# A change to a kernel

A Trainium2 kernel in Tile for eight cores. Each change is traced through the code before it is run; then its result is given, and at the end why.

## The inputs

From the reference program:

~~~python
D_MODEL = 1024
BATCH = 1
SEQ = 1024
DEPTH = 2
CHUNK = 64
Q_BLOCK = 128
MLA_HEADS = 8
MLA_NOPE = 64
MLA_ROPE = 32
MLA_V = 64
Q_LORA = 384
KV_LORA = 256
ROPE_THETA = 10000.0
SB_HEADS = 8
SB_DIM = 64
C_HEADS = 16
C_DIM = 64
LEFT_CHUNKS = 8
BAND = (LEFT_CHUNKS + 1) * CHUNK
REL_CLIP = 256
D_FF = -(-8 * D_MODEL // (3 * 256)) * 256
EVEN_IN = Q_LORA + KV_LORA + MLA_ROPE + 3 * SB_HEADS * SB_DIM
MIX_EVEN = MLA_HEADS * MLA_V + SB_HEADS * SB_DIM
MIX_ODD = C_HEADS * C_DIM
N_EVEN = (DEPTH + 1) // 2
N_ODD = DEPTH // 2
RMS_EPS = 1e-6
kernel_name = "hybrid_mla_stickbreak_chunkband_encoder"
_drawn_inputs = setup_float32
def setup_float32(seed: int = 0) -> dict:
    key = jax.random.key(0)
    ks = jax.random.split(key, 17)
    f32 = jnp.float32
    def nrm(k, shape, fan_in):
        return jax.random.normal(k, shape, f32) * (fan_in ** -0.5)
    def gain(k, shape):
        return 1.0 + 0.05 * jax.random.normal(k, shape, f32)
    return {
        "x": jax.random.normal(ks[0], (BATCH, SEQ, D_MODEL), f32),
        "ev_w_in": nrm(ks[1], (N_EVEN, D_MODEL, EVEN_IN), D_MODEL),
        "ev_g_cq": gain(ks[2], (N_EVEN, Q_LORA)),
        "ev_w_uq": nrm(ks[3], (N_EVEN, Q_LORA, MLA_HEADS * (MLA_NOPE + MLA_ROPE)), Q_LORA),
        "ev_g_ckv": gain(ks[4], (N_EVEN, KV_LORA)),
        "ev_w_ukv": nrm(ks[5], (N_EVEN, KV_LORA, MLA_HEADS * (MLA_NOPE + MLA_V)), KV_LORA),
        "ev_w_out": nrm(ks[6], (N_EVEN, MIX_EVEN, D_MODEL), MIX_EVEN),
        "od_w_qkv": nrm(ks[7], (N_ODD, D_MODEL, 3 * MIX_ODD), D_MODEL),
        "od_rel_bias": 0.1 * jax.random.normal(ks[8], (N_ODD, C_HEADS, 2 * REL_CLIP + 1), f32),
        "od_w_out": nrm(ks[9], (N_ODD, MIX_ODD, D_MODEL), MIX_ODD),
        "g_mix": gain(ks[10], (DEPTH, D_MODEL)),
        "g_ffn": gain(ks[11], (DEPTH, D_MODEL)),
        "w_gate": nrm(ks[12], (DEPTH, D_MODEL, D_FF), D_MODEL),
        "w_up": nrm(ks[13], (DEPTH, D_MODEL, D_FF), D_MODEL),
        "w_down": nrm(ks[14], (DEPTH, D_FF, D_MODEL), D_FF),
        "g_final": gain(ks[15], (D_MODEL,)),
    }
def setup_float32(seed=0):
    import zlib
    import numpy as np
    out = dict(_drawn_inputs(seed))
    spreads = {}
    factors = {'ev_g_cq': 8.0, 'ev_g_ckv': 8.0, 'od_rel_bias': 31.517, 'g_ffn': 5.368}
    for name, (base, spread) in spreads.items():
        noise = np.random.default_rng([zlib.crc32(name.encode()), seed]).standard_normal(out[name].shape)
        drawn = base * np.exp(spread * noise) if base else spread * noise
        out[name] = __import__('jax').numpy.asarray(drawn.astype(out[name].dtype))
    for name, factor in factors.items():
        out[name] = (out[name] * factor).astype(out[name].dtype)
    return out
def setup_inputs():
    return {k: jnp.asarray(v).astype(jnp.bfloat16) for k, v in setup_float32(0).items()}
~~~

## The kernel

This version passes the check below.

~~~python
from contextlib import ExitStack
import numpy as np
import ml_dtypes
import concourse.bass as bass
import concourse.tile as tile
from concourse import mybir
F32, BF, FH = mybir.dt.float32, mybir.dt.bfloat16, mybir.dt.float16
ACT = mybir.ActivationFunctionType
OP = mybir.AluOpType
AX = mybir.AxisListType
T, D, DFF = 1024, 1024, 2816
EPS = 1e-6
ALL8 = ("core_a", "core_b", "hbm")
GROUPS = [list(range(8))]
NEG = -1e30
A2A = "R P S F -> S P R F"
PIECES = ((0, 512), (512, 256), (768, 256))
NU = 11
RING = 19
RING2 = 6
def input_shard_spec():
    return {
        "ev_w_uq": (None, None, ALL8),
        "ev_w_ukv": (None, None, ALL8),
        "od_rel_bias": (None, ALL8, None),
        "x": (None, ALL8, None),
    }
def kernel(tc, ins, outs):
    nc = tc.nc
    pe, dve, act, pool, sp = nc.tensor, nc.vector, nc.scalar, nc.gpsimd, nc.sync
    pid = nc.partition_id()
    p = np.arange(128)
    ident = np.eye(128)
    ntri = -(p[:, None] >= p[None, :]).astype(np.float64)
    nones = -np.ones((128, 128))
    smask = np.where(p[:, None] >= p[None, :], NEG, 0.0)
    cm0 = np.zeros((128, 128))
    cm0[0] = np.where(p < 64, NEG, 0.0)
    cm1 = np.zeros((128, 128))
    cm1[0] = (p >= 64).astype(np.float64)
    anti = ident[::-1]
    cb_np = np.concatenate([ident, ntri, nones, smask, cm0, cm1, anti], 1).astype(ml_dtypes.bfloat16)
    cbd = nc.inline_tensor(np.ascontiguousarray(cb_np), name="cst_bf")
    chd = nc.inline_tensor(ident.astype(np.float16), name="cst_fh")
    inv = 10000.0 ** (-np.arange(0, 32, 2, dtype=np.float64) / 32)
    ang = np.arange(T)[:, None] * inv[None, :]
    c, s = np.cos(ang), np.sin(ang)
    rk = nc.inline_tensor(np.concatenate([c, c, -s, s], 1).astype(np.float32), name="cst_ropek")
    sa = 96.0 ** -0.5
    rq = nc.inline_tensor(np.ascontiguousarray(np.concatenate([c, c, -s, s], 1).T * sa).astype(np.float32), name="cst_ropeq")
    bm = np.zeros((2, 128, 128))
    bm[0] = np.where((p[:, None] < 64) & (p[None, :] >= 64), NEG, 0.0)
    bm[1] = np.where((p[:, None] >= 64) & (p[None, :] < 64), NEG, 0.0)
    bmd = nc.inline_tensor(np.concatenate([bm[1], bm[0]], 1).astype(np.float32), name="cst_band")
    x = ins["x"][0]
    w_in = ins["ev_w_in"][0].rearrange("(o p) f -> p o f", p=128)
    wqs = ins["od_w_qkv"][0].rearrange("(o p) f -> p o f", p=128)
    SYNC, NOSYNC = mybir.DependencyClass.Sync, mybir.DependencyClass.NoSync
    def after(ins_, first, kind=NOSYNC):
        tc.add_manual_dep(ins_.ins, first.ins.name, mybir.DependencyInfo(kind, mybir.DependencyReason.DATA), reason="order")
    def gathers(outs_, srcs):
        sends = []
        with tc.collective(replica_groups=GROUPS, shared_outs=outs_, sems=len(outs_)) as cc:
            for out, src, sem in zip(outs_, srcs, cc.sems):
                inc = cc.remote_dma_broadcast_einops(out, src, remote_sem=sem, repeat="R p f -> S p R f")
                sends.append((sem, inc, cc.last_trigger))
            for out, (sem, inc, _) in zip(outs_, sends):
                cc.wait_inc(sem, inc, acquire=[out])
        return [t for _, _, t in sends]
    def swap(out, src):
        with tc.collective(replica_groups=GROUPS, shared_outs=[out], sems=1) as cc:
            (sem,) = cc.sems
            inc = cc.remote_dma_broadcast_einops(out, src, remote_sem=sem, rearrange=A2A)
            cc.wait_inc(sem, inc, acquire=[out])
            return cc.last_trigger
    def gather(out, src):
        return gathers([out], [src])[0]
    with (
        tc.sbuf_pool(name="const", bufs=1) as cst,
        tc.sbuf_pool(name="wring", bufs=RING) as ring,
        tc.sbuf_pool(name="persist", bufs=1) as per,
        tc.sbuf_pool(name="work", bufs=2) as wkB,
        tc.sbuf_pool(name="small", bufs=4) as sm,
        ExitStack() as phase,
        ExitStack() as banks,
        ExitStack() as order,
    ):
        A = phase.enter_context(tc.sbuf_pool(name="A", bufs=1))
        wk = phase.enter_context(tc.sbuf_pool(name="wkA", bufs=2))
        rings = [ring]
        n_units = [0]
        ps = [None]
        def psum(name):
            banks.close()
            ps[0] = banks.enter_context(tc.psum_pool(name=name, bufs=1, reuse_waits="tile"))
        def bank(tag, bufs, dt=F32, n=512):
            return ps[0].tile([128, n], dt, name=tag, tag=tag, bufs=bufs)
        def mm(name="mm"):
            return bank("mm", 4)
        def acc(name="acc"):
            return bank("acc", 2)
        def tp(dt, name="tp"):
            return bank("tp", 2, dt, 1024)
        psum("ps_a")
        def unit(name):
            n_units[0] += 1
            second = (n_units[0] - 1) % (RING + RING2) >= RING
            return rings[second].tile([128, 2048], BF, name=name, tag="unit")
        LNEXP, SILU = "natural_log_exp_and_others", "silu_and_others"
        def table(name, last=None):
            order.close()
            ld = act.preload_act_table_set(name)
            if last is not None:
                after(ld, last)
            order.enter_context(tc.issue_after(ld.ins))
        table(LNEXP)
        zero = cst.tile([128, 128], BF, name="zero")
        dve.memset(zero[:], 0.0)
        def tiles(ap):
            return ap.rearrange("p (r f) -> p r f", f=128)
        def warm(n, m, last=None):
            for _ in range(n):
                w = pe.matmul(tiles(m[:]), zero[:], zero[:].unsqueeze(1).to_broadcast([128, 4, 128]), start=True, stop=True)
                if last is not None:
                    after(w, last)
        xo = A.tile([128, D], BF, name="xo")
        sp.dma_start(out=xo[:], in_=x[:, :])
        cb = cst.tile([128, 7, 128], BF, name="cb")
        idh = cst.tile([128, 128], FH, name="idh")
        sp.dma_start(out=idh[:], in_=chd[:, :])
        ws = A.tile([128, 8, 192], FH, name="ws")
        ws_raw = ws[:].bitcast(BF)
        for i in range(3):
            sp.dma_start(out=ws_raw[:, :, i * 64:(i + 1) * 64], in_=w_in[:, :, bass.ds(pid * 64 + (672 + 512 * i), 64)])
        gm = cst.tile([128, 4, 8], BF, name="gm")
        sp.dma_start(out=gm[:, 0, :], in_=ins["g_mix"][0].rearrange("(o p) -> p o", p=128))
        wl = A.tile([128, 8, 704], FH, name="wl")
        wl_raw = wl[:].bitcast(BF)[:, :, 0:672]
        for i in range(4):
            sp.dma_start(out=wl_raw[:, 2 * i:2 * i + 2, :], in_=w_in[:, 2 * i:2 * i + 2, 0:672])
        rko = cst.tile([128, 64], F32, name="rko")
        sp.dma_start(out=rko[:], in_=rk[bass.ds(pid * 128, 128), :])
        held = []
        def fetch(out, src):
            d = sp.dma_start(out=out, in_=src)
            for h in held:
                after(d, h, SYNC)
            if holds and n_units[0] >= holds[0][0]:
                held[:] = [holds.pop(0)[1]]
        holds = []
        def load_rows(w, n):
            r = []
            for j in range(n):
                u = unit("u_rows")
                fetch(u[:].rearrange("p (o f) -> p o f", o=2), w[j * 256:(j + 1) * 256, :].rearrange("(o p) f -> p o f", p=128))
                r.append(u[:].rearrange("p (o f) -> p o f", o=2))
            return r
        def load_gu(l):
            for j in range(NU):
                pr = []
                for w in (ins["w_gate"][l], ins["w_up"][l]):
                    u = unit("u_gu")
                    v = u[:].rearrange("p (o f) -> p o f", o=8)
                    fetch(v, w[:, j * 256:(j + 1) * 256].rearrange("(o p) f -> p o f", p=128))
                    pr.append(v)
                yield pr
        def load_dn(l):
            w = ins["w_down"][l].rearrange("(o p) f -> p o f", p=128)
            for p, (lo, wd) in enumerate(PIECES):
                c = 2048 // wd
                for k in range(0, 2 * NU, c):
                    n = min(c, 2 * NU - k)
                    u = unit("u_dn")
                    v = u[:].rearrange("p (o f) -> p o f", o=c)
                    fetch(v[:, 0:n, :], w[:, k:k + n, lo:lo + wd])
                    yield p, k, n, v
        epst = cst.tile([128, 1], F32, name="epst")
        dve.memset(epst[:], EPS)
        last_act = [None]
        def sumsq(src, ss):
            junk = wkB.tile([128, D], BF, name="junk", bufs=1)
            act.activation(out=junk[:, 0:src.shape[1]], in_=src, func=ACT.Square, accum_out=ss)
        def rstd(ss, n, name, scale=None, keep=False):
            v = sm.tile([128, 1], F32, name="v_" + name)
            act.activation(out=v[:], in_=ss, func=ACT.Ln, scale=1.0 / n if scale is None else scale, bias=epst[:])
            r = (cst if keep else sm).tile([128, 1], F32, name="r_" + name)
            last_act[0] = act.activation(out=r[:], in_=v[:], func=ACT.Exp, scale=-0.5)
            return r
        warm(9, bank("ov", 1))
        ss = sm.tile([128, 2], F32, name="ss_x")
        sumsq(xo[:, 0:512], ss[:, 0:1])
        junk2 = wkB.tile([128, 512], BF, name="junk2", bufs=1)
        dve.tensor_tensor_reduce(out=junk2[:], in0=xo[:, 512:1024], in1=xo[:, 512:1024], scale=1.0, scalar=0.0, op0=OP.mult, op1=OP.add, accum_out=ss[:, 1:2])
        s1 = sm.tile([128, 1], F32, name="s1_x")
        dve.tensor_tensor(out=s1[:], in0=ss[:, 0:1], in1=ss[:, 1:2], op=OP.add)
        r0 = rstd(s1[:], D, "x", keep=True)
        uo = A.tile([128, D], FH, name="uo")
        uoT = A.tile([128, 8, 128], FH, name="uoT")
        for half in range(2):
            pt = tp(FH)
            ptv = pt[:].rearrange("p (o f) -> p o f", o=8)
            sl = slice(half * 512, half * 512 + 512)
            dve.tensor_scalar(out=uo[:, sl], in0=xo[:, sl], scalar1=r0[:], scalar2=None, op0=OP.mult)
            for o in range(4 * half, 4 * half + 4):
                pe.transpose(ptv[:, o, :], uo[:, o * 128:(o + 1) * 128], idh[:])
            (act.copy if half else dve.tensor_copy)(out=uoT[:, 4 * half:4 * half + 4, :], in_=ptv[:, 4 * half:4 * half + 4, :])
        xA = A.tile([128, 8, 1024], FH, name="xA")
        trig = gather(xA[:], uoT[:].rearrange("p o f -> p (o f)"))
        def late(out, in_):
            after(sp.dma_start(out=out, in_=in_), trig, SYNC)
        idb, ntri_t, nones_t, smask_t, cm0_t, cm1_t, anti_t = [cb[:, i, :] for i in range(7)]
        late(out=cb[:], in_=cbd[:, :].rearrange("p (a b) -> p a b", a=7))
        gcq = cst.tile([128, 3], BF, name="gcq")
        late(out=gcq[:], in_=ins["ev_g_cq"][0].rearrange("(o p) -> p o", p=128))
        gckv = cst.tile([128, 2], BF, name="gckv")
        late(out=gckv[:], in_=ins["ev_g_ckv"][0].rearrange("(o p) -> p o", p=128))
        wuq_raw = cst.tile([128, 3, 96], BF, name="wuq_raw")
        late(out=wuq_raw[:], in_=ins["ev_w_uq"][0].rearrange("(o p) f -> p o f", p=128))
        wukv_raw = cst.tile([128, 2, 128], BF, name="wukv_raw")
        late(out=wukv_raw[:], in_=ins["ev_w_ukv"][0].rearrange("(o p) f -> p o f", p=128))
        rqt = A.tile([128, T], F32, name="rqt")
        late(out=rqt[64:128, :], in_=rq[:, :])
        for i, g in enumerate((ins["g_mix"][1], ins["g_ffn"][0], ins["g_ffn"][1])):
            late(out=gm[:, 1 + i, :], in_=g.rearrange("(o p) -> p o", p=128))
        xv = xA[:].rearrange("p r (o f) -> p r o f", o=8)
        for o in range(8):
            dve.tensor_scalar(out=ws[:, o, :], in0=ws_raw[:, o, :], scalar1=gm[:, 0, o:o + 1], scalar2=None, op0=OP.mult)
        for o in range(8):
            dve.tensor_scalar(out=wl[:, o, 0:672], in0=wl_raw[:, o, :], scalar1=gm[:, 0, o:o + 1], scalar2=None, op0=OP.mult)
            pool.tensor_copy(out=wl[:, o, 672:688], in_=wl[:, o, 656:672])
            pool.tensor_copy(out=wl[:, o, 688:704], in_=wl[:, o, 640:656])
        idf = cst.tile([128, 128], F32, name="idf")
        dve.tensor_copy(out=idf[:], in_=idh[:])
        msg = A.tile([128, 768], FH, name="msg")
        la, lb = bank("zs", 5), bank("zs", 5)
        for o in range(8):
            pe.matmul(la[:, 0:384], uoT[:, o, :], wl[:, o, 0:384], start=o == 0, stop=o == 7)
            mlat = pe.matmul(lb[:, 0:320], uoT[:, o, :], wl[:, o, 384:704], start=o == 0, stop=o == 7)
        warm(8, bank("ov", 1), mlat)
        lat = A.tile([128, 768], FH, name="lat")
        pool.memset(lat[:, 640:704], 0.0)
        def latent(src, n, out, name):
            ss = sm.tile([128, 1], F32, name="ss_" + name)
            sumsq(src, ss[:])
            r = rstd(ss[:], n, name)
            dve.tensor_scalar(out=out, in0=src, scalar1=r[:], scalar2=None, op0=OP.mult)
        latent(la[:, 0:384], 384, lat[:, 0:384], "q")
        latent(lb[:, 0:256], 256, lat[:, 384:640], "k")
        t1 = sm.tile([128, 32], F32, name="t1")
        t2 = sm.tile([128, 32], F32, name="t2")
        dve.tensor_tensor(out=t1[:], in0=lb[:, 256:288], in1=rko[:, 0:32], op=OP.mult)
        dve.tensor_tensor(out=t2[:], in0=lb[:, 288:320], in1=rko[:, 32:64], op=OP.mult)
        dve.tensor_tensor(out=lat[:, 704:736], in0=t1[:], in1=t2[:], op=OP.add)
        dve.tensor_copy(out=lat[:, 736:768], in_=lat[:, 704:736])
        pt = tp(FH)
        for o in range(6):
            pe.transpose(pt[:, o * 128:(o + 1) * 128], lat[:, o * 128:(o + 1) * 128], idh[:])
        dve.tensor_copy(out=msg[:, 0:384], in_=pt[:, 0:384])
        act.copy(out=msg[:, 384:768], in_=pt[:, 384:768])
        mA = A.tile([128, 8, 768], FH, name="mA")
        held.append(gather(mA[:], msg[:]))
        latv = mA[:].rearrange("p r (o f) -> p r o f", o=6)
        rbx = cst.tile([2, 768], BF, name="rbx")
        sp.dma_start(out=rbx[:, 0:513], in_=ins["od_rel_bias"][0])
        dve.tensor_copy(out=rbx[:, 513:768], in_=rbx[:, 512:513].to_broadcast([2, 255]))
        rbd = nc.dram_tensor("rb_ext", [2, 768], BF)
        sp.dma_start(out=rbd[:, :], in_=rbx[:])
        wo0 = []
        for j in range(4):
            u = unit("u_rows")
            v = u[:].rearrange("p (o f) -> p o f", o=2)
            for b in range(2):
                fetch(v[b * 64:b * 64 + 64], ins["ev_w_out"][0][b * 512 + j * 128:b * 512 + j * 128 + 128, :].rearrange("(o p) f -> p o f", p=64))
            wo0.append(v)
        qb = A.tile([128, T], FH, name="qb")
        kb = A.tile([128, T], FH, name="kb")
        pool.memset(qb[64:128, :], 0.0)
        pool.memset(kb[64:128, :], 0.0)
        vb = A.tile([128, 8, 64], FH, name="vb")
        def stick_qk(ch):
            m = bank("zs", 5)
            for o in range(8):
                pe.matmul(m[:], ws[:, o, 0:128], xv[:, ch * 4:ch * 4 + 4, o, :], start=o == 0, stop=o == 7)
            sl = slice(ch * 512, ch * 512 + 512)
            act.mul(out=qb[0:64, sl], in_=m[0:64, :], mul=0.125)
            dve.tensor_copy(out=kb[0:64, sl], in_=m[64:128, :])
        def stick_v():
            m = bank("zs", 5)
            for t in range(8):
                for o in range(8):
                    pe.matmul(m[:, t * 64:(t + 1) * 64], xv[:, t, o, :], ws[:, o, 128:192], start=o == 0, stop=o == 7)
            dve.tensor_copy(out=vb[:], in_=m[:].rearrange("p (t f) -> p t f", t=8))
        wtile, sps = {}, {}
        def stick(ch, kt, fill=0):
            end = ch * 512 + 512
            qs = max(ch * 512, kt * 128)
            n = end - qs
            z = bank("zs", 5)
            diag = kt >= 4 * ch
            zm = pe.matmul(z[:, 0:n], kb[:, kt * 128:(kt + 1) * 128], qb[:, qs:end], start=True, stop=not diag)
            if diag:
                zm = pe.matmul(z[:, 0:128], idb, smask_t, start=False, stop=True)
            if fill:
                warm(fill, bank("ov", 1), zm)
            e = wk.tile([128, 512], F32, name="e", bufs=4)
            act.activation(out=e[:, 0:n], in_=z[:, 0:n], func=ACT.Exp)
            act.activation(out=e[:, 0:n], in_=e[:, 0:n], func=ACT.Ln, bias=1.0)
            spt = wk.tile([128, 512], BF, name="spt", bufs=9)
            dve.scalar_tensor_tensor(out=spt[:, 0:n], in0=e[:, 0:n], scalar=80.0, in1=z[:, 0:n], op0=OP.min, op1=OP.max)
            later = [v for (c2, _), v in sps.items() if c2 == ch]
            pe.matmul(z[:, 0:n], ntri_t, spt[:, 0:n], start=False, stop=not later, skip_group_check=True)
            for i, (s2, qs2) in enumerate(later):
                pe.matmul(z[:, qs2 - qs:n], nones_t, s2[:, 0:end - qs2], start=False, stop=i == len(later) - 1, skip_group_check=True)
            if ch:
                w = xA[:].bitcast(BF)[:, kt, 0:512]
            else:
                w = A.tile([128, 512], BF, name=f"w{kt}")[:]
            act.activation(out=w[:, 0:n], in_=z[:, 0:n], func=ACT.Exp)
            sps[ch, kt] = (spt, qs)
            wtile[ch, kt] = (w, qs)
        wlf = wl[:].rearrange("p o f -> p (o f)")
        otk = wlf[:, 0:1024].rearrange("p (t f) -> p t f", t=8)
        oT = wlf[:, 1024:2048].rearrange("p (t f) -> p t f", t=8)
        oA = per.tile([128, 8, 128], FH, name="oA", tag="oA")
        last_pe = [None]
        def stick_out(ch):
            ov = bank("ov", 1)
            for t in range(4 * ch, 4 * ch + 4):
                for k in range(t + 1):
                    w, qs = wtile[ch, k]
                    pe.matmul(ov[:, (t % 4) * 64:(t % 4) * 64 + 64], w[:, t * 128 - qs:t * 128 - qs + 128], vb[:, k, :], start=k == 0, stop=k == t)
            dve.tensor_copy(out=otk[:, 4 * ch:4 * ch + 4, 64:128], in_=ov[:, 0:256].rearrange("p (t f) -> p t f", t=4))
            pt = tp(FH)
            for t in range(4):
                last_pe[0] = pe.transpose(pt[:, t * 128:(t + 1) * 128], otk[:, 4 * ch + t, :], idh[:])
            act.copy(out=oT[:, 4 * ch:4 * ch + 4, :], in_=pt[:, 0:512].rearrange("p (t f) -> p t f", t=4))
        def latent_weights():
            wuq = cst.tile([128, 3, 128], FH, name="wuq")
            for o in range(3):
                pool.tensor_scalar(out=wuq[:, o, 0:96], in0=wuq_raw[:, o, :], scalar1=gcq[:, o:o + 1], scalar2=None, op0=OP.mult)
            pool.tensor_copy(out=wuq[:, :, 96:112], in_=wuq[:, :, 80:96])
            pool.tensor_copy(out=wuq[:, :, 112:128], in_=wuq[:, :, 64:80])
            wukv = cst.tile([128, 2, 128], FH, name="wukv")
            for o in range(2):
                pool.tensor_scalar(out=wukv[:, o, :], in0=wukv_raw[:, o, :], scalar1=gckv[:, o:o + 1], scalar2=None, op0=OP.mult)
            return wuq, wukv
        wuq, wukv = latent_weights()
        qa, ka = wlf[:, 2048:3072], wlf[:, 3072:4096]
        va = A.tile([128, 8, 64], FH, name="va")
        def mla_proj(ch):
            sl = slice(ch * 512, ch * 512 + 512)
            rs = slice(ch * 4, ch * 4 + 4)
            m = bank("zs", 5)
            for o in range(3):
                pe.matmul(m[:], wuq[:, o, :], latv[:, rs, o, :], start=o == 0, stop=o == 2)
            act.mul(out=qa[0:64, sl], in_=m[0:64, :], mul=float(sa))
            dve.tensor_tensor(out=qa[64:128, sl], in0=m[64:128, :], in1=rqt[64:128, sl], op=OP.mult)
            m = bank("zs", 5)
            for o in range(2):
                pe.matmul(m[:], wukv[:, o, :], latv[:, rs, 3 + o, :], start=o == 0, stop=o == 1)
            act.copy(out=ka[0:64, sl], in_=m[0:64, :])
            pool.tensor_copy(out=ka[64:128, sl].rearrange("p (r f) -> p r f", r=4), in_=latv[64:128, rs, 5, :])
            m = bank("ov", 1)
            for t in range(4):
                for o in range(2):
                    pe.matmul(m[:, t * 64:(t + 1) * 64], latv[:, 4 * ch + t, 3 + o, :], wukv[:, o, 64:128], start=o == 0, stop=o == 1)
            dve.tensor_copy(out=va[:, 4 * ch:4 * ch + 4, :], in_=m[:, 0:256].rearrange("p (t f) -> p t f", t=4))
        def mla(t):
            kend = (t + 1) * 128
            nch = (kend + 511) // 512
            scs = []
            mx = sm.tile([128, 2], F32, name="mx")
            for i in range(nch):
                lo, hi = i * 512, min(kend, i * 512 + 512)
                sc = bank("zs", 5)
                last = hi == kend
                pe.matmul(sc[:, 0:hi - lo], qa[:, t * 128:(t + 1) * 128], ka[:, lo:hi], start=True, stop=not last)
                if last:
                    pe.matmul(sc[:, hi - lo - 128:hi - lo], cm0_t, cm1_t, start=False, stop=True)
                dve.tensor_reduce(out=mx[:, i:i + 1], in_=sc[:, 0:hi - lo], axis=AX.X, op=OP.max, negate=True)
                scs.append((sc, lo, hi))
            if nch == 2:
                nm = sm.tile([128, 1], F32, name="nm")
                dve.tensor_tensor(out=nm[:], in0=mx[:, 0:1], in1=mx[:, 1:2], op=OP.min)
            else:
                nm = mx
            pr = wk.tile([128, 1024], BF, name="pr")
            su = sm.tile([128, 2], F32, name="su")
            for i, (sc, lo, hi) in enumerate(scs):
                act.activation(out=pr[:, lo:hi], in_=sc[:, 0:hi - lo], func=ACT.Exp, bias=nm[:, 0:1], accum_out=su[:, i:i + 1])
            ri = sm.tile([128, 1], F32, name="ri")
            if nch == 2:
                dve.tensor_tensor(out=ri[:], in0=su[:, 0:1], in1=su[:, 1:2], op=OP.add)
                dve.reciprocal(out=ri[:], in_=ri[:])
            else:
                dve.reciprocal(out=ri[:], in_=su[:, 0:1])
            pt = tp(BF)
            for k in range(t + 1):
                pe.transpose(pt[:, k * 128:(k + 1) * 128], pr[:, k * 128:(k + 1) * 128], idb)
            prT = wk.tile([128, 1024], BF, name="prT")
            dve.tensor_copy(out=prT[:, 0:kend], in_=pt[:, 0:kend])
            ov = bank("ov", 1)
            for k in range(t + 1):
                pe.matmul(ov[:, 0:64], prT[:, k * 128:(k + 1) * 128], va[:, k, :], start=k == 0, stop=k == t)
            dve.tensor_scalar(out=otk[:, t, 0:64], in0=ov[:, 0:64], scalar1=ri[:], scalar2=None, op0=OP.mult)
        stick_qk(0)
        stick_qk(1)
        for kt in range(3, -1, -1):
            stick(0, kt, 1)
        stick_v()
        for i in range(0):
            stick(1, 7 - i, 1)
        mla_proj(0)
        mla_proj(1)
        for i in range(8):
            if i + 0 < 8:
                stick(1, 7 - i - 0)
            mla(7 - i)
        stick_out(0)
        stick_out(1)
        a2a = swap(oA[:], oT)
        holds.append((RING - 2, a2a))
        def residual(a, res, h, p, rp, ss, ut, g=None, rho=None):
            lo, w = PIECES[p]
            sl, n, o0 = slice(lo, lo + w), w // 128, lo // 128
            if rho is None:
                dve.tensor_tensor(out=h[:, sl], in0=a[:, 0:w], in1=res[:, sl], op=OP.add)
            else:
                dve.scalar_tensor_tensor(out=h[:, sl], in0=a[:, 0:w], scalar=rho[:], in1=res[:, sl], op0=OP.mult, op1=OP.add)
            sumsq(h[:, sl], ss[:, p:p + 1])
            if ut is None:
                return
            un = wkB.tile([128, 512], FH, name="un")
            dve.tensor_scalar(out=un[:, 0:w], in0=h[:, sl], scalar1=rp[:], scalar2=None, op0=OP.mult)
            pt = tp(FH)
            for o in range(n):
                last_pe[0] = pe.transpose(pt[:, o * 128:(o + 1) * 128], un[:, o * 128:(o + 1) * 128], idh[:])
            ptv = pt[:, 0:w].rearrange("p (o f) -> p o f", o=n)
            if g is None:
                dve.tensor_copy(out=ut[:, o0:o0 + n, :], in_=ptv)
            else:
                dve.tensor_tensor(out=ut[:, o0:o0 + n, :], in0=ptv, in1=g[:, o0:o0 + n].unsqueeze(2).to_broadcast([128, n, 128]), op=OP.mult)
        def stats(ss, rp, name):
            ir = sm.tile([128, 1], F32, name="ir_" + name)
            dve.reciprocal(out=ir[:], in_=rp[:])
            s1 = sm.tile([128, 1], F32, name="s1_" + name)
            dve.tensor_reduce(out=s1[:], in_=ss[:], axis=AX.X, op=OP.add)
            r = rstd(s1[:], D, name, keep=True)
            rho = cst.tile([128, 1], F32, name="rho_" + name)
            dve.tensor_tensor(out=rho[:], in0=r[:], in1=ir[:], op=OP.mult)
            return r, rho
        def out_proj(src, units, res, rp, g, name):
            h = per.tile([128, D], F32, name="h_" + name, tag="h", bufs=2)
            ut = per.tile([128, 8, 128], FH, name="ut", tag="ut")
            ss = sm.tile([128, 3], F32, name="ss_" + name)
            for p, (lo, w) in enumerate(PIECES):
                a = acc()
                for r in range(8):
                    pe.matmul(a[:, 0:w], src[:, r, :], units[r // 2][:, r % 2, lo:lo + w], start=r == 0, stop=r == 7)
                residual(a, res, h, p, rp, ss, ut, g)
            r, rho = stats(ss, rp, name)
            return h, ut, r, rho
        psum("ps_f0")
        warm(7, acc(), last_pe[0])
        xres = per.tile([128, D], BF, name="xres")
        pool.tensor_copy(out=xres[:], in_=xo[:])
        phase.close()
        C = phase.enter_context(tc.sbuf_pool(name="C", bufs=1, reuse_waits="tile"))
        wk = phase.enter_context(tc.sbuf_pool(name="wkC", bufs=2, reuse_waits="tile"))
        rings.append(phase.enter_context(tc.sbuf_pool(name="wring2", bufs=RING2, reuse_waits="tile")))
        def behind(out, src):
            after(sp.dma_start(out=out, in_=src), a2a, SYNC)
        bias, hank = [], []
        bmt = C.tile([128, 2, 128], F32, name="bmt")
        behind(bmt[:], bmd[:, :].rearrange("p (a b) -> p a b", a=2))
        for hd_ in range(2):
            H = C.tile([128, 512], BF, name=f"hank{hd_}")
            base = rbd[hd_:hd_ + 1, 129:130]
            behind(H[:], bass.AP(tensor=base.tensor, offset=base.offset, ap=[[1, 128], [1, 512]]))
            hank.append(H)
        wq = C.tile([128, 8, 384], FH, name="wq")
        wq_raw = wq[:].bitcast(BF).rearrange("p o (a b) -> p o a b", a=3)
        for i in range(3):
            behind(wq_raw[:, :, i, :], wqs[:, :, bass.ds(pid * 128 + 1024 * i, 128)])
        h0, ut, r1, rho = out_proj(oA, wo0, xres, r0, gm[:, 2, :], "f0")
        def ffn(l, ut, rho, hook=None):
            table(SILU, last_act[0])
            hT = per.tile([128, 2 * NU, 128], BF, name="hT", tag="hT")
            gus = list(load_gu(l))
            dns = list(load_dn(l))
            for j in range(NU):
                m = mm("gu")
                for i in range(4):
                    for o in range(8):
                        pe.matmul(m[:, i * 128:i * 128 + 128], gus[j][i // 2][:, o, i % 2 * 128:i % 2 * 128 + 128], ut[:, o, :], start=o == 0, stop=o == 7)
                if j == 0:
                    mr = acc("rbc")
                    pe.matmul(mr[:, 0:128], rho[:].to_broadcast([128, 128]), idf[:], start=True, stop=True)
                    rbc = per.tile([128, 128], F32, name="rbc", tag="rbc")
                    act.copy(out=rbc[:], in_=mr[:, 0:128])
                gr = wkB.tile([128, 256], F32, name="gr")
                dve.tensor_tensor(out=tiles(gr[:]), in0=tiles(m[:, 0:256]), in1=rbc[:].unsqueeze(1).to_broadcast([128, 2, 128]), op=OP.mult)
                sg = wkB.tile([128, 256], F32, name="sg")
                si = act.activation(out=sg[:], in_=gr[:], func=ACT.Silu)
                dve.tensor_tensor(out=hT[:, 2 * j:2 * j + 2, :], in0=tiles(m[:, 256:512]), in1=tiles(sg[:]), op=OP.mult)
                if j == 4 and hook:
                    hook()
            table(LNEXP, si)
            a = None
            for p, k, n, v in dns:
                if k == 0:
                    a = acc("d")
                wd = PIECES[p][1]
                for i in range(n):
                    pe.matmul(a[:, 0:wd], hT[:, k + i, :], v[:, i, :], start=k + i == 0, stop=k + i == 2 * NU - 1)
                if k + n == 2 * NU:
                    yield p, a
        def band_tables():
            for hd_ in range(2):
                H = hank[hd_]
                b = C.tile([128, 640], F32, name=f"bias{hd_}")
                pb = mm("pb")
                for d in range(4):
                    pe.matmul(pb[:, (3 - d) * 128:(4 - d) * 128], H[:, d * 128:(d + 1) * 128], anti_t, start=True, stop=True)
                dve.tensor_copy(out=b[:, 128:512], in_=pb[:, 0:384])
                dve.tensor_tensor(out=b[:, 512:640], in0=pb[:, 384:512], in1=bmt[:, 1, :], op=OP.add)
                dve.tensor_tensor(out=b[:, 0:128], in0=pb[:, 0:128], in1=bmt[:, 0, :], op=OP.add)
                bias.append(b)
            for o in range(8):
                pool.tensor_scalar(out=wq[:, o, :], in0=wq_raw[:, o].rearrange("p a b -> p (a b)"), scalar1=gm[:, 1, o:o + 1], scalar2=None, op0=OP.mult)
        h1 = per.tile([128, D], F32, name="h1", tag="h", bufs=2)
        ss = sm.tile([128, 3], F32, name="ss_m")
        land = [C.tile([128, 8, 512], FH, name=f"land{i}") for i in range(2)]
        landing = [land[0][:], land[1][:, :, 0:256], land[1][:, :, 256:512]]
        m1 = C.tile([128, 1024], FH, name="m1")
        rhos = C.tile([128, 8], F32, name="rhos")
        def pieces():
            for p, a in ffn(0, ut, rho, band_tables):
                residual(a, h0, h1, p, r1, ss, m1[:].rearrange("p (o f) -> p o f", o=8), None, rho)
                lo, w = PIECES[p]
                yield m1[:, lo:lo + w]
            stat.extend(stats(ss, r1, "m"))
            yield stat[1][:]
        stat = []
        trigs = gathers([*landing, rhos[:].unsqueeze(2)], pieces())
        r2, rho = stat
        held.clear()
        held.append(trigs[1])
        u1v = [b[:].rearrange("p r (o f) -> p r o f", o=4) for b in land]
        wo1 = load_rows(ins["od_w_out"][0], 4)
        q1 = [C.tile([128, T], FH, name=f"q1_{i}") for i in range(2)]
        dve.memset(q1[0][64:128, :], 0.0)
        dve.memset(q1[1][0:64, :], 0.0)
        k1 = C.tile([128, T], FH, name="k1")
        v1 = C.tile([128, 8, 128], FH, name="v1")
        ms = []
        warm(7, acc(), last_pe[0])
        for ch in range(2):
            rs = slice(ch * 4, ch * 4 + 4)
            for c in range(2):
                m = mm()
                ms.append(m)
                for o in range(4):
                    pe.matmul(m[:], wq[:, o, c * 128:c * 128 + 128], u1v[0][:, rs, o, :], start=o == 0, stop=False)
        for ch in range(2):
            sl, rs = slice(ch * 512, ch * 512 + 512), slice(ch * 4, ch * 4 + 4)
            for c in range(2):
                m = ms[2 * ch + c]
                for o in range(4):
                    pe.matmul(m[:], wq[:, 4 + o, c * 128:c * 128 + 128], u1v[1][:, rs, o, :], start=False, stop=o == 3)
                if c == 0:
                    mr = acc("rbc")
                    for t in range(4):
                        pe.matmul(mr[:, t * 128:(t + 1) * 128], rhos[:, 4 * ch + t:4 * ch + t + 1].to_broadcast([128, 128]), idf[:], start=True, stop=True)
                    rb = wk.tile([128, 512], F32, name="rbc1", bufs=1)
                    act.copy(out=rb[:], in_=mr[:])
                    mr = tiles(rb[:])
                    for i in range(2):
                        ps_ = slice(i * 64, i * 64 + 64)
                        dve.scalar_tensor_tensor(out=tiles(q1[i][ps_, sl]), in0=tiles(m[ps_, :]), scalar=0.125, in1=mr[ps_], op0=OP.mult, op1=OP.mult)
                else:
                    dve.tensor_tensor(out=tiles(k1[:, sl]), in0=tiles(m[:]), in1=mr, op=OP.mult)
        def band_v(ch):
            rs = slice(ch * 4, ch * 4 + 4)
            m = bank("ov", 2)
            for t in range(4):
                for o in range(8):
                    pe.matmul(m[:, t * 128:(t + 1) * 128], u1v[o // 4][:, ch * 4 + t, o % 4, :], wq[:, o, 256:384], start=o == 0, stop=o == 7)
            dve.tensor_tensor(out=v1[:, rs, :], in0=m[:].rearrange("p (t f) -> p t f", t=4), in1=rhos[:, rs].unsqueeze(2).to_broadcast([128, 4, 128]), op=OP.mult)
        o1T = C.tile([128, 8, 128], FH, name="o1T")
        o1A = per.tile([128, 8, 128], FH, name="o1A", tag="oA")
        psum("ps_b")
        def band_scores(t):
            k0 = max(0, t - 4)
            n = (t - k0 + 1) * 128
            su = sm.tile([128, 2], F32, name="su1", bufs=6)
            mx = sm.tile([128, 2], F32, name="mx1")
            prs = []
            for hd_ in range(2):
                if hd_ == 0 or n > 512:
                    s2 = bank("s2", 2, n=1024)
                sc = s2[:, 512 * hd_:512 * hd_ + n] if n <= 512 else s2[:, 0:n]
                for lo in range(0, n, 512):
                    hi = min(n, lo + 512)
                    pe.matmul(sc[:, lo:hi], q1[hd_][:, t * 128:(t + 1) * 128], k1[:, k0 * 128 + lo:k0 * 128 + hi], start=True, stop=True)
                ss = wk.tile([128, 640], F32, name="ssb")
                dve.tensor_tensor_reduce(out=ss[:, 0:n], in0=sc, in1=bias[hd_][:, 640 - n:640], scale=1.0, scalar=-3e38, op0=OP.add, op1=OP.max, accum_out=mx[:, hd_:hd_ + 1])
                nm = sm.tile([128, 1], F32, name="nm1")
                dve.tensor_scalar(out=nm[:], in0=mx[:, hd_:hd_ + 1], scalar1=-1.0, scalar2=None, op0=OP.mult)
                pr = wk.tile([128, 640], BF, name="pr1", bufs=6)
                act.activation(out=pr[:, 0:n], in_=ss[:, 0:n], func=ACT.Exp, bias=nm[:], accum_out=su[:, hd_:hd_ + 1])
                prs.append(pr)
            return t, n, su, prs
        def band_turn(t, n, su, prs):
            nk = n // 128
            prT = wk.tile([128, 1280], BF, name="prT1")
            for hd_ in range(2):
                if hd_ == 0 or n > 512:
                    pt = tp(BF)
                at = pt[:, 512 * hd_:512 * hd_ + n] if n <= 512 else pt[:, 0:n]
                for k in range(nk):
                    pe.transpose(at[:, k * 128:(k + 1) * 128], prs[hd_][:, k * 128:(k + 1) * 128], idb)
                (act.copy if hd_ else dve.tensor_copy)(out=prT[:, 640 * hd_:640 * hd_ + n], in_=at)
            return t, nk, su, prT
        def band_out(t, nk, su, prT):
            k0 = t + 1 - nk
            ov = bank("ov", 2)
            for hd_ in range(2):
                for k in range(nk):
                    pe.matmul(ov[:, hd_ * 64:hd_ * 64 + 64], prT[:, 640 * hd_ + k * 128:640 * hd_ + (k + 1) * 128], v1[:, k0 + k, hd_ * 64:hd_ * 64 + 64], start=k == 0, stop=k == nk - 1)
            ri = sm.tile([128, 2], F32, name="ri1")
            dve.reciprocal(out=ri[:], in_=su[:])
            otk1 = wk.tile([128, 128], FH, name="otk1")
            dve.tensor_tensor(out=otk1[:].rearrange("p (h f) -> p h f", h=2), in0=ov[:, 0:128].rearrange("p (h f) -> p h f", h=2), in1=ri[:].unsqueeze(2).to_broadcast([128, 2, 64]), op=OP.mult)
            return t, ov, otk1
        def band_end(t, ov, otk1):
            pt = ov[:, 256:320].bitcast(FH)
            last_pe[0] = pe.transpose(pt, otk1[:], idh[:])
            act.copy(out=o1T[:, t, :], in_=pt)
        scored = [band_scores(7)]
        band_v(1)
        scored.append(band_scores(6))
        band_v(0)
        turned = [band_turn(*scored.pop(0))]
        done = []
        for t in range(7, -1, -1):
            if t > 1:
                scored.append(band_scores(t - 2))
            if t:
                turned.append(band_turn(*scored.pop(0)))
            done.append(band_out(*turned.pop(0)))
            if t < 7:
                band_end(*done.pop(0))
        band_end(*done.pop(0))
        holds.append((n_units[0] + 15, swap(o1A[:], o1T[:])))
        psum("ps_f1")
        warm(7, acc(), last_pe[0])
        h2, ut, r3, rho = out_proj(o1A, wo1, h1, r2, gm[:, 3, :], "f1")
        gfin = C.tile([128, D], BF, name="gfin")
        after(sp.dma_start(out=gfin[:], in_=ins["g_final"][:].unsqueeze(0).to_broadcast([128, D])), trigs[2], SYNC)
        out = outs[0][0].rearrange("(r p) f -> p r f", p=128)
        h3 = per.tile([128, D], F32, name="h3", tag="h", bufs=2)
        ss = sm.tile([128, 3], F32, name="ss_fin")
        y = C.tile([128, D], FH, name="y")
        rhof = C.tile([128, 8], F32, name="rhof")
        def pieces_out():
            for p, a in ffn(1, ut, rho):
                lo, w = PIECES[p]
                sl = slice(lo, lo + w)
                residual(a, h2, h3, p, r3, ss, None, None, rho)
                dve.scalar_tensor_tensor(out=y[:, sl], in0=h3[:, sl], scalar=r3[:], in1=gfin[:, sl], op0=OP.mult, op1=OP.mult)
                yield y[:, sl]
            yield stats(ss, r3, "fin")[1][:]
        gathers([*landing, rhof[:].unsqueeze(2)], pieces_out())
        for q in range(4):
            yo = unit("yo")[:].rearrange("p (r f) -> p r f", r=2)
            for i in range(2):
                t = 2 * q + i
                dve.tensor_scalar(out=yo[:, i, 0:512], in0=land[0][:, t, :], scalar1=rhof[:, t:t + 1], scalar2=None, op0=OP.mult)
                if t % 4 == 1:
                    dve.tensor_scalar(out=yo[:, i, 512:1024], in0=land[1][:, t, :], scalar1=rhof[:, t:t + 1], scalar2=None, op0=OP.mult)
                else:
                    act.mul(out=yo[:, i, 512:1024], in_=land[1][:, t, :], mul=rhof[:, t:t + 1])
                if q == 0:
                    sp.dma_start(out=out[:, t:t + 1, :], in_=yo[:, i:i + 1, :])
            if q:
                sp.dma_start(out=out[:, 2 * q:2 * q + 2, :], in_=yo)
        order.close()
~~~

## The check

Each version is built for the chip and then run in the instruction-level simulator with its race detector on. The run must end, and the outputs must be finite and agree with the reference within bounds. A version can fail by a data race, a semaphore race, a deadlock, NaN or inf, wrong values, a read of memory that it has not written, or a refusal by the build. The simulator fills memory that was never written with NaN and refuses most reads of bytes that still belong to an earlier tile. Tile gives a tile its slot at its first write; tiles of one tag take their slots in the order in which the code first writes them, while other ready work may be reordered; a deadlock over slots is found when the kernel is built.

## Change 1, to the kernel above

~~~diff
--- before.py
+++ after.py
@@ -533,16 +533,22 @@
         land = [C.tile([128, 8, 512], FH, name=f"land{i}") for i in range(2)]
         landing = [land[0][:], land[1][:, :, 0:256], land[1][:, :, 256:512]]
         m1 = C.tile([128, 1024], FH, name="m1")
-        rhos = C.tile([128, 8], F32, name="rhos")
+        rall = C.tile([128, 8, 129], F32, name="rall")
+        rown = C.tile([128, 129], F32, name="rown")
         def pieces():
             for p, a in ffn(0, ut, rho, band_tables):
                 residual(a, h0, h1, p, r1, ss, m1[:].rearrange("p (o f) -> p o f", o=8), None, rho)
                 lo, w = PIECES[p]
                 yield m1[:, lo:lo + w]
             stat.extend(stats(ss, r1, "m"))
-            yield stat[1][:]
+            mr = acc("rbc")
+            pe.matmul(mr[:, 0:128], stat[1][:].to_broadcast([128, 128]), idf[:], start=True, stop=True)
+            act.copy(out=rown[:, 0:128], in_=mr[:, 0:128])
+            dve.tensor_copy(out=rown[:, 128:129], in_=stat[1][:])
+            yield rown[:]
         stat = []
-        trigs = gathers([*landing, rhos[:].unsqueeze(2)], pieces())
+        trigs = gathers([*landing, rall[:]], pieces())
+        rrow, rcol = rall[:, :, 0:128], rall[:, :, 128:129]
         r2, rho = stat
         held.clear()
         held.append(trigs[1])
@@ -553,40 +559,31 @@
         dve.memset(q1[1][0:64, :], 0.0)
         k1 = C.tile([128, T], FH, name="k1")
         v1 = C.tile([128, 8, 128], FH, name="v1")
-        ms = []
-        warm(7, acc(), last_pe[0])
-        for ch in range(2):
+        def proj(m, c, ch, half):
+            for o in range(4):
+                pe.matmul(m[:], wq[:, 4 * half + o, c * 128:c * 128 + 128], u1v[half][:, ch * 4:ch * 4 + 4, o, :], start=half == 0 and o == 0, stop=half == 1 and o == 3)
+        def band_q(m, ch):
             rs = slice(ch * 4, ch * 4 + 4)
-            for c in range(2):
-                m = mm()
-                ms.append(m)
-                for o in range(4):
-                    pe.matmul(m[:], wq[:, o, c * 128:c * 128 + 128], u1v[0][:, rs, o, :], start=o == 0, stop=False)
-        for ch in range(2):
-            sl, rs = slice(ch * 512, ch * 512 + 512), slice(ch * 4, ch * 4 + 4)
-            for c in range(2):
-                m = ms[2 * ch + c]
-                for o in range(4):
-                    pe.matmul(m[:], wq[:, 4 + o, c * 128:c * 128 + 128], u1v[1][:, rs, o, :], start=False, stop=o == 3)
-                if c == 0:
-                    mr = acc("rbc")
-                    for t in range(4):
-                        pe.matmul(mr[:, t * 128:(t + 1) * 128], rhos[:, 4 * ch + t:4 * ch + t + 1].to_broadcast([128, 128]), idf[:], start=True, stop=True)
-                    rb = wk.tile([128, 512], F32, name="rbc1", bufs=1)
-                    act.copy(out=rb[:], in_=mr[:])
-                    mr = tiles(rb[:])
-                    for i in range(2):
-                        ps_ = slice(i * 64, i * 64 + 64)
-                        dve.scalar_tensor_tensor(out=tiles(q1[i][ps_, sl]), in0=tiles(m[ps_, :]), scalar=0.125, in1=mr[ps_], op0=OP.mult, op1=OP.mult)
-                else:
-                    dve.tensor_tensor(out=tiles(k1[:, sl]), in0=tiles(m[:]), in1=mr, op=OP.mult)
+            for i in range(2):
+                ps_ = slice(i * 64, i * 64 + 64)
+                dve.scalar_tensor_tensor(out=tiles(q1[i][ps_, ch * 512:ch * 512 + 512]), in0=tiles(m[ps_, :]), scalar=0.125, in1=rrow[ps_, rs], op0=OP.mult, op1=OP.mult)
+        warm(2, acc(), last_pe[0])
+        first = [(1, 1), (1, 0), (0, 1)]
+        ms = [mm() for _ in first]
+        for half in range(2):
+            for m, (c, ch) in zip(ms, first):
+                proj(m, c, ch, half)
+                if half and c:
+                    dve.tensor_tensor(out=tiles(k1[:, ch * 512:ch * 512 + 512]), in0=tiles(m[:]), in1=rrow[:, ch * 4:ch * 4 + 4], op=OP.mult)
+                elif half:
+                    band_q(m, ch)
         def band_v(ch):
             rs = slice(ch * 4, ch * 4 + 4)
             m = bank("ov", 2)
             for t in range(4):
                 for o in range(8):
                     pe.matmul(m[:, t * 128:(t + 1) * 128], u1v[o // 4][:, ch * 4 + t, o % 4, :], wq[:, o, 256:384], start=o == 0, stop=o == 7)
-            dve.tensor_tensor(out=v1[:, rs, :], in0=m[:].rearrange("p (t f) -> p t f", t=4), in1=rhos[:, rs].unsqueeze(2).to_broadcast([128, 4, 128]), op=OP.mult)
+            dve.tensor_tensor(out=v1[:, rs, :], in0=m[:].rearrange("p (t f) -> p t f", t=4), in1=rcol[:, rs].to_broadcast([128, 4, 128]), op=OP.mult)
         o1T = C.tile([128, 8, 128], FH, name="o1T")
         o1A = per.tile([128, 8, 128], FH, name="o1A", tag="oA")
         psum("ps_b")
@@ -640,6 +637,10 @@
         scored = [band_scores(7)]
         band_v(1)
         scored.append(band_scores(6))
+        m = bank("ov", 2)
+        for half in range(2):
+            proj(m, 0, 0, half)
+        band_q(m, 0)
         band_v(0)
         turned = [band_turn(*scored.pop(0))]
         done = []
~~~

### Trace

1. Hunks in order.
 (a) `rhos` [128,8] F32 leaves pool C. `rall` [128,8,129] F32 and `rown` [128,129] F32 enter it.
 (b) `pieces()` gains an `acc("rbc")` bank, a float32 matmul, an `act.copy` and a `dve.tensor_copy`, and yields `rown[:]`. The fourth gather lands in `rall[:]`; `rrow` and `rcol` are views of it.
 (c) The four-bank projection loop, its broadcast matmuls and the wkC tile `rbc1` go. `proj` and `band_q` come, with three `mm` banks and `warm(2, ...)`.
 (d) `band_v` scales by `rcol`.
 (e) The query projection of chunk 0 moves behind `scored.append(band_scores(6))`, into a bank of tag `ov` in `ps_b`.

2. Is the new matmul right? `stat[1][:].to_broadcast([128, 128])` is stationary and `idf` is moving, both F32. The result is out[m,n] = sum over k of rho[k]·I[k,n] = rho[n], the same on every row m. `rown[:, 0:128]` is then the row form, and column 128 holds rho[p]. Both are written before `yield rown[:]`, and `stat` is filled by `stat.extend` just before. The formula holds.

3. Does the `acc` ring allow it? Tag `acc` has 2 slots. Its order is d0, d1, d2, the new rbc, then the tile of `warm(2, ...)`. The rbc takes d1's slot, whose readers are in `residual` of piece 1, already issued. The warm tile takes d2's slot, read by `residual` of piece 2. No wait points forward.

4. Does the gather have matching shapes? The source is [128,129]; the destination is [128,8,129], in the form "S p R f" with f = 129. Before it was [128,1] into [128,8,1]. The semaphore count is still `len(outs_)` = 4, with four yields: three pieces plus `rown`. `zip` pulls the same number, and `trigs[1]` and `trigs[2]` keep their meaning.

5. Are the operands legal? `rrow[ps_, rs]` is [64,4,128] with a row step of 129 elements, matching `tiles(m[ps_, :])`. For i = 1 both inputs and the output start at partition 64. Only `m` is in PSUM; the Trainium skill (PSUM) allows a VectorE instruction one tensor input from there. `rcol[:, rs]` is [128,4,1], broadcast to [128,4,128]. Alignment is 4 bytes throughout. Nothing illegal shows.

6. Do the accumulation groups hold? `first = [(1, 1), (1, 0), (0, 1)]` takes three of the four `mm` slots. Half 0 opens each bank with `start` at o == 0; half 1 closes each with `stop` at o == 3. Each group has its own bank, so no clearing of bits crosses groups. Weights go through `4 * half + o`, values 0..7, against `u1v[half]`, o 0..3, the same pairing as in the removed code.

7. Is q or k read before it is written? `band_scores(7)` has k0 = 3 and n = 640, reading k1 columns 384..1023 and q1 columns 896..1023. Both k chunks and q chunk 1 are written before. `band_scores(6)` reads q1 columns 768..895, chunk 1. In the loop t = 7 calls `band_scores(5)`, t = 6 calls 4, and t = 5 calls 3, the first to read q chunk 0. `band_q(m, 0)` stands in the code before that loop. The zero halves still come from the two memsets. The order is sound.

8. Does the `ov` tag in `ps_b` deadlock? Its first writes run: `band_v(1)` slot 0, `m` slot 1, `band_v(0)` slot 0, `band_out(7)` slot 1. The slot of `m` is freed by `band_q`, issued earlier. PSUM holds s2 2×2 banks, tp 2 and ov 2: 8 in all, unchanged.

9. Does SBUF still fit? Growth: `rall` is 8·129·4 = 4128 bytes, `rown` 516, padded to 544. Gone: `rhos` 32 and `rbc1` 2048. The net is +2592, so the phase C total needs adding up, per partition, with each tile rounded to 32 bytes.
 const: zero 256, cb 1792, idh 256, gm 64, rko 256, epst 32, r_x 32, gcq 32, gckv 32, wuq_raw 576, wukv_raw 512, idf 512, rbx 1536, wuq 768, wukv 512, eight kept r/rho 256: 7424.
 ring: 19·4096 = 77824.
 persist: oA 2048, xres 2048, h 8192, ut 2048, hT 5632, rbc 512: 20480.
 work: junk 2048, junk2 1024, un, gr and sg 2048 each: 9216.
 small: 32 tags at 4·32 = 4096, t1 and t2 1024, su1 192: 5312.
 These sum to 120256.

10. Phase C after the change: bmt 1024, hank 2048, wq 6144, bias 5120, land 16384, m1 2048, rall 4128, rown 544, q1 4096, k1 2048, v1 2048, o1T 2048, gfin 2048, y 2048, rhof 32: 51808. wkC: ssb 5120, pr1 7680, prT1 5120, otk1 512: 18432. wring2: 6·4096 = 24576. Sum 94816. The total is 120256 + 94816 = 215072.

11. What is the limit? The Trainium skill (SBUF) gives 224 KiB active, less 16 KiB of descriptor scratch: about 208 KiB, or 212992 bytes. Before the change phase C came to 92224 and the whole to 212480, 512 bytes below that figure. As a cross-check, phase A: pool A 66560 and wkA (e 8192, spt 9216, pr 4096, prT 4096) 25600 make 92160, whole 212416. Both phases end just below 212992, which suggests pools sized against it. After the change the total exceeds it by 2080 bytes.

12. Could something else free 2080 bytes? `m1`, `y` and `land` have their own tags in a `bufs=1` pool, so none shares a slot with `rall`. `rbc1` was the only work tile removed, and it is already counted. RING, RING2 and the other buffer counts are untouched. The uncertainty lies in the padding of the small tiles: without it the small and const pools would shrink by more than 3 KiB and the kernel would fit. The page on tiles states the padding, though, so the sum stands.

13. Weighing. The data flow, the shapes, the PSUM slots and the order of q and k close in steps 2 to 8; the riskiest read there, q chunk 0, is closed by `band_q(m, 0)` before the loop. The space sum does not close: `rall` stores the row form of rho for all eight ranks at 4128 bytes, in a phase that had about half a KiB left. This would be met while the build places the pools, ahead of any run. The forecast is a refusal for lack of SBUF space, with some doubt over the exact limit and padding.

Verdict before the run: the build refuses it (chance of passing: 27 in 100).

### Result

The version was refused by the build.

~~~text
ValueError: Not enough space for pool "wring2" with 24 kb per partition, max_allocated=0 in MemoryType.SB. There was 21.8125 kb per partition left
Pool allocated at kernel.py:554
~~~

## Trying a fix

Steps 9 to 11 found this fault. "wring2" needs 24 kb and 21.8125 kb was left: 2240 bytes short, after a net growth of 2592. A repair must return 2240; `y` on the slot of `m1` and `rown` on one of `ssb` return 2592 and keep F32.

~~~diff
--- before.py
+++ after.py
@@ -535,5 +535,5 @@
         m1 = C.tile([128, 1024], FH, name="m1")
         rall = C.tile([128, 8, 129], F32, name="rall")
-        rown = C.tile([128, 129], F32, name="rown")
+        rown = wk.tile([128, 129], F32, name="rown", tag="ssb")
         def pieces():
             for p, a in ffn(0, ut, rho, band_tables):
@@ -663,5 +663,5 @@
         h3 = per.tile([128, D], F32, name="h3", tag="h", bufs=2)
         ss = sm.tile([128, 3], F32, name="ss_fin")
-        y = C.tile([128, D], FH, name="y")
+        y = C.tile([128, D], FH, name="y", tag="m1")
         rhof = C.tile([128, 8], F32, name="rhof")
         def pieces_out():
~~~

The pools return to the footprint that passed: 21.8125 kb plus 2592 bytes is 24928 bytes, above the 24576 needed. `m1` is last read by the sends of the three pieces that `pieces()` yields, long before `y` is written. `rown` takes one of two `ssb` slots, and a later `ssb` waits for its send; no wait points forward. The risk is how the release of a send source is ordered, or a second fault in the change that the refusal hid. Chance of passing: 81 in 100.

The patched version passed the check.

The pass confirms that 2592 bytes returned are enough and that neither shared slot brings a race or deadlock. It does not show the exact limit, and the patched version was not run on a chip. The patch cures the fault and keeps the F32 row form. By the sizes `y` alone returns 2048 and `rown` alone 544, so both hunks are needed. Given up are separate slots: `y` waits for the sends of `m1`, one `ssb` for that of `rown`.

## Why change 1 failed

The deciding rule is that pools that live together must fit one partition: the message applies it, and the Trainium skill's SBUF page gives about 208 KiB as usable. Before the change the peers' rho arrived as one value per rank, in `rhos`, and the row form was rebuilt in `rbc1` one chunk at a time, which left about 352 bytes spare.

On a chip. The build refuses this version, so no program exists and nothing reaches a chip.

The trace in hindsight. The forecast was right, and by the real cause. Steps 9 to 11 decided it.

Step 11, "the total exceeds it by 2080 bytes": the message's shortage is 160 more. Step 13, "about half a KiB left": 2592 − 2240 leaves about 352. The printed lines do not show where the 160 bytes go; the limit of 212992 was taken from the skill page's approximate figure.

The doubt in step 12 about padding is settled on the side of the refusal. The failing version was never run, so steps 2 to 8 went untested there. The patched version keeps those lines, apart from the slots of `rown` and `y`, and passes the check.

To carry over. When a change replaces a small per-rank value with a broadcast copy for all ranks, add up in bytes every pool that is live with it, and compare the net growth with the space the passing kernel left, not with the size of the one removed work tile.
